# A change to a kernel

A Trainium2 kernel in raw Bass. Each change is traced through the code before it is run; then its result is given, and at the end why.

## The inputs

From the reference program:

~~~python
D_MODEL = 1024
BATCH = 1
SEQ = 1024
DEPTH = 1
N_META = 16
EPS = 1e-6
POOL_WINDOWS = (2, 4, 8, 16)
N_POOL_GROUPS = 4
D_POOL = D_MODEL // 2
POOL_GROUP = D_POOL // N_POOL_GROUPS
N_HEADS = 8
D_LAT = D_MODEL // 8
N_IDX_HEADS = 8
D_IDX = 32
INDEX_SCALE = (N_IDX_HEADS ** -0.5) * (D_IDX ** -0.5)
ATTN_SCALE = D_LAT ** -0.5
Q_BLOCK = 128
TOP_K_MAX = 256
D_CONV = D_MODEL // 2
CONV_WIDTH = 3
N_BRANCH = 3
D_FF = -(-8 * D_MODEL // (3 * 256)) * 256
SPLITS = (D_POOL, N_HEADS * D_LAT, D_LAT, N_IDX_HEADS * D_IDX, D_IDX,
          N_IDX_HEADS, D_CONV, D_CONV, D_CONV, N_BRANCH * D_MODEL)
N_IN = sum(SPLITS)
MEM_LEN = 256
HEAD_DIM = 64
CHUNK = 128
A_GROUPS = 4
A_WIDTH = D_MODEL // 2
A_GROUP_W = A_WIDTH // A_GROUPS
SWA_HEADS = 4
SWA_KV_HEADS = 2
SWA_WIDTH = SWA_HEADS * HEAD_DIM
SWA_KV_WIDTH = SWA_KV_HEADS * HEAD_DIM
WINDOW = 128
MEM_HEADS = 4
MEM_WIDTH = MEM_HEADS * HEAD_DIM
MIX_WIDTH = A_WIDTH + SWA_WIDTH + MEM_WIDTH
N_BUCKETS = 32
NEG = -1e30
def setup_inputs(seed=0):
    out = dict(first_inputs(seed))
    for name, value in second_inputs(seed + 1).items():
        if name != "x":
            out[name + "_2"] = value
    return out
def setup_inputs(seed=0):
    import zlib
    import numpy as np
    out = dict(_drawn_inputs(seed))
    spreads = {}
    factors = {'b_gate': 8.0,
     'kv_norm_g': 3.459,
     'mem_norm_g_2': 8.0,
     'v_norm_g_2': 17.576,
     'v_norm_b_2': 41.808,
     'attn_sinks_2': 129.772,
     'b_spatial_2': 5.51,
     'rel_bias_2': 28.044}
    for name, (base, spread) in spreads.items():
        noise = np.random.default_rng([zlib.crc32(name.encode()), seed]).standard_normal(out[name].shape)
        drawn = base * np.exp(spread * noise) if base else spread * noise
        out[name] = __import__('jax').numpy.asarray(drawn.astype(out[name].dtype))
    for name, factor in factors.items():
        out[name] = (out[name] * factor).astype(out[name].dtype)
    return out
~~~

## The kernel

This version passes the check below. Parts that the changes do not touch are left out, as marked.

~~~python
from contextlib import ExitStack
import numpy as np
import concourse.bass as bass
from concourse import mybir
ALU = mybir.AluOpType
ACT = mybir.ActivationFunctionType
F32 = mybir.dt.float32
F32R = mybir.dt.float32r
P = 128
D = 1024
KD = D // P
S = 1024
META = 16
T = S + META
# ... lines 15 to 18 left out
ATTN_SCALE = P ** -0.5
D_FF = 2816
FC = D_FF // P
BANK = 512
# ... lines 23 to 30 left out
REAL = [(META, BANK), (META + BANK, BANK)]
# ... lines 32 to 34 left out
def block_keys(b):
    return META + P * (b + 1)
# ... lines 37 to 43 left out
def linear_plan():
    panels, tiles = [], []
    def panel(key, n_tiles):
        panels.append(key)
        tiles.extend((key, j) for j in range(n_tiles))
    panels += [("c", 0), ("kw", 0)]
    tiles += [(("c", 0), 0), (("kw", 0), 0), (("c", 0), 1), (("c", 0), 2), (("kw", 0), 1), (("kw", 0), 2)]
    for m in range(2):
        panel(("qi", m), 2)
    tiles.extend((("csum", 0), j) for j in range(3))
    tiles.append((("wtok", 0), 0))
    for m in range(4):
        panel(("u", m), 3)
        if m == 2:
            tiles.extend((("ctok", 0), j) for j in range(3))
# ... lines 59 to 79 left out
    return panels, tiles
# ... lines 81 to 84 left out
        ticks.extend((key, j) for j in range(n))
# ... lines 86 to 120 left out
def build(nc, I, out, scratch):
# ... lines 122 to 154 left out
    def panel_source(key):
        kind, m = key
        cols = {"c": C0, "kw": KI0, "qi": QI0 + P * m, "u": U0 + P * m, "q": Q0 + P * m, "cb": CB0 + P * m,
                "cc": CC0 + P * m, "cu": CU0 + P * m, "g0": G0 + P * m, "g1": G0 + D + P * m, "g2": G0 + 2 * D + P * m}
        if kind in cols:
            w, c = w_in, cols[kind]
        elif kind == "poolw":
# ... lines 162 to 165 left out
    with ExitStack() as ctx:
        at = [1152]
        def place(name, shape, dt, offset=None):
            if offset is None:
                offset = at[0]
                at[0] += -(-int(np.prod(shape[1:])) * 4 // 32) * 32
            return nc.alloc_sbuf_tensor_at(name, shape, dt, offset=offset)
        def sem(name):
            return ctx.enter_context(nc.semaphore(name))
        x_hi = place("x_hi", [P, KD, T], F32R)
        x_lo = place("x_lo", [P, KD, T], F32R)
# ... lines 177 to 182 left out
        c_hi = place("c_hi", [P, T], F32R)
        c_lo = place("c_lo", [P, T], F32R)
        ck_hi = place("ck_hi", [P, 9, P], F32R)
        ck_lo = place("ck_lo", [P, 9, P], F32R)
        RA = at[0]
        at[0] += 4 * 2 * T * 4
        RB = at[0]
        at[0] += KD * S * 4
        ident = place("ident", [P, P], F32)
        ones = place("ones", [P, P], F32)
        vec = place("vec", [P, 89], F32)
        w_tok = place("w_tok", [P, NB, 8], F32)
        ss = place("ss", [P, 9], F32)
        rstd = place("rstd", [P, 9], F32)
# ... lines 197 to 218 left out
        ST = at[0]
        VEC = {}
        rows = 0
        for name in ("norm1_g", "norm2_g", "final_g", "pre_norm_g_2", "post_norm_g_2", "mem_norm_g_2", "b_gate",
                     "pool_scale", "conv_w", "kv_norm_g"):
            VEC[name] = rows
            rows += int(np.prod(I[name].shape)) // P
        def v(name, n):
            return vec[:, VEC[name] + n:VEC[name] + n + 1]
        x_tok = place("x_tok", [P, 9, D], F32, RA)
        qi_hi = place("qi_hi", [P, 2, S], F32R, RA)
# ... lines 230 to 236 stand in the diff
        br_lo = place("br_lo", [P, 4, S], F32R, RA + 16 * S)
        mix = place("mix", [P, KD, S], F32, RB)
        logit = place("logit", [P, 2, 4, T], F32, RA)
        xt_f = place("xt_f", [P, KD, T], F32, 1152 + 2 * KD * T * 4 + 6 * KD * P * 4)
        xtr = place("xtr", [P, 4, BANK], F32, W_RAW + 32 * S)
        vec_rows = place("vec_rows", [P, P], F32, ST)
        junk = place("junk", [P, 2, D], F32, ST + 512)
        relu_s = place("relu_s", [P, 4, BANK], F32, RA + 16 * S + 8 * T)
# ... lines 245 to 251 stand in the diff
        y_s = place("y_s", [P, 2, S], F32, ST + 8 * S)
        mix_s = place("mix_s", [P, 2, BANK], F32, ST + 16 * S)
        cv = place("cv", [P, 6, T], F32, ST)
        q_f = place("q_f", [P, HEADS, P], F32, ST)
        q_hi = place("q_hi", [P, 2, HEADS, P], F32R, ST + 4 * S)
        q_lo = place("q_lo", [P, 2, HEADS, P], F32R, ST + 12 * S)
        o_f = place("o_f", [P, KD, BANK], F32, RB)
        pt_hi = place("pt_hi", [P, 3, BANK], F32R, RB + 16 * S)
        pt_lo = place("pt_lo", [P, 3, BANK], F32R, RB + 22 * S)
        g1h = place("g1h", [P, 2, BANK], F32, RB + 28 * S)
        mh = [place("mh0", [P, KD, BANK], F32, RB), place("mh1", [P, KD, BANK], F32, RA)]
# ... lines 263 to 266 left out
        n_st = [place(f"n_st{q}", [P, BANK], F32, (RA + 28 * S if q < 2 else 1152 + 2 * KD * T * 4 + 6 * KD * P * 4 + 16 * S) + 2 * S * q) for q in range(4)]
# ... lines 268 to 278 left out
        def xb(low, prod, k):
# ... lines 280 to 282 left out
            return (x_lo if low else x_hi)[:, m + k, t0:t0 + BANK]
        SLOTS = 6
        wr_hi = place("wr_hi", [P, SLOTS, BANK], F32R, RA)
        wr_lo = place("wr_lo", [P, SLOTS, BANK], F32R, RA + SLOTS * BANK * 4)
        tw = place("tw", [P, 4, BANK], F32, RA + 2 * SLOTS * BANK * 4)
        rawg = [place("rawg0", [P, 2, BANK], F32, ST + 4 * S), place("rawg1", [P, 2, BANK], F32, RA - 8 * S)]
        rawu = [place("rawu0", [P, 2, BANK], F32, ST + 12 * S), place("rawu1", [P, 2, BANK], F32, RA - 4 * S)]
# ... lines 290 to 294 left out
        def piece(name, m, h):
            return place(name, [P, BANK], F32, RB + 4 * S * m + 2 * S * h)
        a_st = [[[piece(f"a{par}{who}{h}", 4 * par + 2 * who + h, 0) for h in range(2)] for who in range(2)] for par in range(2)]
        a_cmb = [piece(f"ac{k}", k, 1) for k in range(4)]
        def sr(low, s):
            k = s % SLOTS
            if s >= 5 * HJ - 1:
                return (x_lo if low else x_hi)[:, k, BANK:S]
            return x_hi[:, k, 0:BANK] if not low else x_lo[:, k, 0:BANK] if k < 4 else x_hi[:, k + 2, 0:BANK]
        d1 = place("d1", [P, 4, BANK], F32, W_RAW)
        d2 = place("d2", [P, 4, BANK], F32, W_RAW + BLOCK)
        late = [place(f"late{f}", [P, BANK], F32, 1152 + f // 2 * KD * T * 4 + (6 + f % 2) * T * 4 + BANK * 4) for f in range(4)]
        d4 = [late[f][:, :] for f in range(4)]
        acc2 = [[place(f"acc2{st}", [P, BANK], F32, (30 - 12 * st) * S + 1152 + 2 * KD * T * 4 + 6 * KD * P * 4), late[st]] for st in range(2)]
        n_sq2 = [place("n_sqa", [P, 2, BANK], F32, RA + 24 * S), place("n_sqb", [P, 2, BANK], F32, ST + 8 * S)]
        RS = 1152 + 2 * KD * T * 4 + 6 * KD * P * 4
        x2_s = place("x2_s", [P, 4, S], F32, RA + 16 * S)
        memt_hi = place("memt_hi", [P, KD, MEM], F32R, RS)
        memt_lo = place("memt_lo", [P, KD, MEM], F32R, RS + 8 * S)
        vln_lo = place("vln_lo", [P, NB, BANK], F32R, RA + 16 * S)
        vd_hi = place("vd_hi", [P, NB, 2, P], F32R, RA)
        vd_lo = place("vd_lo", [P, NB, 2, P], F32R, RA + 8 * S)
        kd_hi = place("kd_hi", [P, 2, S], F32R, RA + 16 * S)
        kd_lo = place("kd_lo", [P, 2, S], F32R, RA + 24 * S)
        wy = place("wy", [P, NB, BANK], F32, RA)
        mem_junk = place("mem_junk", [P, 2, D], F32, W_RAW + 16 * S)
        av_s = place("av_s", [P, 4, S], F32, RB)
        vln_hi = place("vln_hi", [P, NB, BANK], F32R, RB + 16 * S)
        mq_hi = place("mq_hi", [P, 2, S], F32R, RB)
        mq_lo = place("mq_lo", [P, 2, S], F32R, RB + 8 * S)
        sq_hi = place("sq_hi", [P, 2, S], F32R, RB + 16 * S)
        sq_lo = place("sq_lo", [P, 2, S], F32R, RB + 24 * S)
        x2_tok = place("x2_tok", [P, NB, D], F32, RB)
        yz = place("yz", [P, KD, S], F32, RS)
        mem_tok = place("mem_tok", [P, 2, D], F32, RS + 16 * S)
# ... lines 330 to 336 left out
        o_s = [place(f"o_s{n}", [P, D], F32, ST + (0, 4, 8, 20)[n] * S) for n in range(4)]
        wo_at = [RA + 16 * S, RA + 24 * S] + [RS + 8 * S * n for n in range(4)]
        wo_hi = [place(f"wo_hi{n}", [P, D], F32R, o) for n, o in enumerate(wo_at)]
        wo_lo = [place(f"wo_lo{n}", [P, D], F32R, o + 4 * S) for n, o in enumerate(wo_at)]
# ... lines 341 to 356 left out
        fg_row = place("fg_row", [P, D], F32, ST + 24 * S)
        pg = place("pg", [P, D], F32, ST + 12 * S)
        sq_junk = place("sq_junk", [P, 2, BANK], F32, ST + 16 * S)
        ps = ctx.enter_context(nc.psum_tensor("ps", [P, 8, BANK], F32))
        x_load = [sem(f"x_load{r}") for r in range(9)]
        vec_load, const_ready, vec_full, vec_ready = sem("vec_load"), sem("const_ready"), sem("vec_full"), sem("vec_ready")
        xr_full, xr_dve, xr_act, xts_store = sem("xr_full"), sem("xr_dve"), sem("xr_act"), sem("xts_store")
        raw_load = [sem("raw_load0"), sem("raw_load1")]
        whi_done, wlo_done, lin_full, pair_full = sem("whi_done"), sem("wlo_done"), sem("lin_full"), sem("pair_full")
        sq_done, ms_done, inv_done, rt_done, xs_done = sem("sq_done"), sem("ms_done"), sem("inv_done"), sem("rt_done"), sem("xs_done")
        xt_full, xhi_done, xlo_done = sem("xt_full"), sem("xhi_done"), sem("xlo_done")
        csq_done, craw_done, cms_done, cinv_done = sem("csq_done"), sem("craw_done"), sem("cms_done"), sem("cinv_done")
        crt_done, cn_done, chi_done, clo_done = sem("crt_done"), sem("cn_done"), sem("chi_done"), sem("clo_done")
# ... lines 370 to 373 left out
        u_done, pool_step, pool_sub, pooled_done = sem("u_done"), sem("pool_step"), sem("pool_sub"), sem("pooled_done")
# ... lines 375 to 402 left out
        XGROUPS = [(0, [0, 1, 2, 3], BANK), (BANK, [4, 5, 6, 7], BANK), (2 * BANK, [8], META)]
        def tile_rows(r):
            return P if r < 8 else META
# ... lines 406 to 422 left out
        xl_odd, XL_ODD_0 = xlo_done, 24
# ... lines 424 to 433 left out
        wd_load, WD_LOAD_0 = x_load[0], 32
# ... lines 435 to 438 left out
        raw_pair, RAW_PAIR_0 = x_load[1:3], [16, 16]
        wst_load, WST_LOAD_0 = x_load[3:7], [16, 16, 16, 16]
        sst_load, SST_LOAD_0 = x_load[7:9] + g1_load, [16, 16, 128, 128]
# ... lines 442 to 447 left out
        lnrt_done, LNRT_0 = rt_done, 3
        vlnhi_done, VLNHI_0 = xhi_done, 3 * KD
# ... lines 450 to 477 left out
        ofhi_done, OFHI_0 = vec_ready, 1
        oflo_even, OFLO_EVEN_0 = const_ready, 5
        oflo_odd, OFLO_ODD_0 = vec_full, 1
# ... lines 481 to 483 left out
        vn_sub, VSUB_0 = xs_done, 9
# ... lines 485 to 494 left out
        up_full, UP_0 = xt_full, 24
# ... lines 496 to 522 left out
        def released(key, j):
# ... lines 524 to 534 left out
            s, per = {"c": (craw_done, 3), "kw": (kif_done, 3), "qi": (qilo_done, 2), "csum": (cms_done, 3),
# ... lines 536 to 607 left out
                p = AT2["wout", k]
                return w_hi[:, p % 2, :], w_lo[:, p % 2, :]
            return wo_hi[k - 2][:, :], wo_lo[k - 2][:, :]
        block = ctx.enter_context(nc.Block())
        @block.sync
        def _(sp):
# ... lines 614 to 620 stand in the diff
                    sp.wait_ge(wlo_done, p - 1)
                dst = w_raw[:, p % 2, 0:width(p)]
                sp.dma_start(dst.rearrange("p (k c) -> p k c", c=P) if len(src.shape) == 3 else dst, src).then_inc(raw_load[p % 2], 16)
            w_gu, w_dn = I["w_gate_up"][0], I["w_down"][0]
            def load_pair(n):
                for raw, c in ((rawg, CHUNKS[n] * P), (rawu, CHUNKS[n] * P + D_FF)):
# ... lines 627 to 637 left out
                    sp.wait_ge(gy_done, n - 1)
                h, m = n // KD, n % KD
                sp.dma_start(g1h[:, n % 2, :], g1_scratch[m][:, half(h)]).then_inc(g1_load[n % 2], 16)
            def load_residual(n):
                if n >= 4:
                    sp.wait_ge(h_done, n - 3)
# ... lines 644 to 654 stand in the diff
                    sp.wait_ge(kif_done, 3)
                    for j in range(1, 4):
                        sp.dma_start(ki_f[32 * j:32 * j + 32, :], ki_f[0:32, :]).then_inc(ki_copies, 16)
                kind, m = key
                if kind == "wc" and m >= 4:
# ... lines 660 to 740 left out
            def down_weights(p, j):
                return (w_dn[P * j:P * j + P, 0:BANK], wt_scratch[1, j], wt_scratch[0, j], w_dn[P * (HJ + j):P * (HJ + j) + P, 0:BANK],
                        w_dn[P * (HJ + j):P * (HJ + j) + P, BANK:D], wt_scratch[2, j], wt_scratch[3, j])[p]
# ... lines 744 to 807 left out
        def _(pe):
# ... lines 809 to 828 left out
                    if extra is not None:
                        mm = extra(j, b)
                    mm.then_inc(lin_full, 1)
                    if behind is not None:
                        behind(j, 1)
# ... lines 834 to 875 stand in the diff
                    if k == KD - 1:
# ... lines 877 to 889 stand in the diff
            for j, (t0, w) in enumerate(FULL):
                b = open_tile(TILE_AT[("csum", 0), j])
                pe.wait_ge(csq_done, j + 1)
                pe.matmul(ps[:, b, 0:w], ones[:, :], c_sq[:, t0:t0 + w], start=True, stop=True).then_inc(lin_full, 1)
            b = open_tile(TILE_AT[("wtok", 0), 0])
            pe.wait_ge(kif_done, 3)
            for r in range(NB):
                mm = pe.transpose(ps[:, b, 8 * r:8 * r + 8], w_row[32:40, P * r:P * r + P], ident[32:40, 32:40])
# ... lines 898 to 910 left out
            def scored_product(kind, m, chunks):
# ... lines 912 to 914 left out
                product((kind, m), x_hi, x_lo, chunks, behind=behind)
            for m in range(4):
                scored_product("u", m, FULL)
                if m == 2:
                    pe.wait_ge(cn_done, 1)
                    for j, (t0, tiles, _) in enumerate(XGROUPS):
                        b = open_tile(TILE_AT[("ctok", 0), j])
                        for r in tiles:
                            mm = pe.transpose(ps[0:tile_rows(r), b, P * (r % 4):P * (r % 4) + P], c_sq[:, P * r:P * r + tile_rows(r)], ident[:, :])
# ... lines 924 to 935 left out
            for m in range(KD):
                product(("g0", m), x_hi, x_lo, REAL)
# ... lines 938 to 940 left out
            for m in range(4):
                product(("cc", m), x_hi, x_lo, FULL)
                product(("cu", m), x_hi, x_lo, FULL)
                product(("cb", m), x_hi, x_lo, REAL)
            for m in range(KD):
                product(("g2", m), x_hi, x_lo, REAL)
# ... lines 947 to 963 left out
            def dense(i, parts=(0, 1)):
                key, j = BEHIND[i]
                p, n = PANEL_AT[key], TILE_AT[key, j]
                if 0 in parts:
# ... lines 968 to 970 left out
                    elif i == 3:
                        for before in TILES[n - 4:n]:
                            pe.wait_ge(*released(*before))
                    elif i == 4:
# ... lines 975 to 981 left out
                for k in [k for part in parts for k in range(4 * part, 4 * part + 4)]:
                    for e, (w, r) in enumerate(((w_hi, x_hi), (w_hi, x_lo), (w_lo, x_hi))):
# ... lines 984 to 991 left out
            def turn(g, r):
                blk = GROUPS[g][0]
                n = (CHUNKS_TO[g - 1] if g else 0) + r
                k = META if r == blk + 1 else P
                if n >= 2:
                    pe.wait_ge(ptlo_done, n - 1)
                for h in range(4):
                    mm = pe.transpose(ps[0:k, n % 2, P * h:P * h + P], logit[:, g % 2, h, P * r:P * r + k], ident[:, :])
                mm.then_inc(trans_full, 1)
            def weigh(g, r):
                blk = GROUPS[g][0]
                n = (CHUNKS_TO[g - 1] if g else 0) + r
                k = META if r == blk + 1 else P
# ... lines 1005 to 1007 left out
                elif r == 0 and g >= 1:
# ... lines 1009 to 1013 left out
            for g, (blk, hg) in enumerate(GROUPS):
# ... lines 1015 to 1018 left out
                elif g in AROUND:
# ... lines 1020 to 1039 left out
            for m in range(KD):
                product(("wb1", m), x_hi, x_lo, [(BANK, BANK)])
# ... lines 1042 to 1049 left out
            for h in range(2):
                for m in range(KD):
                    product(("wo%d" % h, m), x_hi, x_lo, [HALF[h]], ready=KD * h if m == 0 else None)
# ... lines 1053 to 1173 left out
            def turn_residual(first):
                for n in range(first, first + 4):
                    r, h = n // 2, n % 2
                    b = upper(("x2", n))
                    for c in range(4):
                        mm = pe.transpose(ps[:, b, P * c:P * c + P], mix[:, 4 * h + c, P * r:P * r + P], ident[:, :])
                    mm.then_inc(up_full, 1)
            def both_panels(j, t0):
# ... lines 1182 to 1185 left out
                for k in range(KD):
                    pe.wait_ge(nlo_odd if k % 2 else nlo_even, 4 * j + k // 2 + 1)
                    for m in range(2):
                        for i, (wt, r) in enumerate(((w_hi, x_hi), (w_hi, x_lo), (w_lo, x_hi))):
# ... lines 1190 to 1196 left out
            linear(("au", 0), 0, x_hi, x_lo, 0, BANK)
# ... lines 1198 to 1201 left out
            for g in range(4):
                mm = pe.transpose(ps[:, b, P * g:P * g + P], w_sp[:, g, :], ident[:, :])
# ... lines 1204 to 1208 left out
            for r in range(2):
                for c in range(2):
                    mm = pe.transpose(ps[:, b, MEM * r + P * c:MEM * r + P * c + P], mv_f[:, c, P * r:P * r + P], ident[:, :])
            mm.then_inc(up_full, 1)
            final_norm_sums(1, 3)
            linear(("au", 1), 0, x_hi, x_lo, 0, BANK)
# ... lines 1215 to 1218 left out
            def turn_values(n):
# ... lines 1220 to 1222 left out
                for c in range(4):
                    mm = pe.transpose(ps[:, b, P * c:P * c + P], av_s[:, m, BANK * h + P * c:BANK * h + P * c + P], ident[:, :])
# ... lines 1225 to 1235 left out
            for m in range(4):
                linear(("av", m), 0, x_hi, x_lo, 0, BANK, (lambda: turn_values(2 * m - 1)) if m else None)
                linear(("av", m), 1, x_hi, x_lo, BANK, BANK)
                turn_values(2 * m)
            linear(("au", 2), 0, x_hi, x_lo, 0, BANK, lambda: turn_values(7))
# ... lines 1241 to 1244 left out
            linear(("au", 2), 1, x_hi, x_lo, BANK, BANK)
            spatial(0)
            linear(("au", 3), 0, x_hi, x_lo, 0, BANK)
            spatial(1)
            spatial(2)
            linear(("au", 3), 1, x_hi, x_lo, BANK, BANK)
            spatial(3)
            spatial(4)
            linear(("sk", 0), 0, x_hi, x_lo, 0, BANK)
            spatial(5)
            spatial(6)
            linear(("sk", 0), 1, x_hi, x_lo, BANK, BANK)
# ... lines 1257 to 1259 left out
            for n in range(2):
                b = upper(("svt", n))
                for c in range(4):
                    mm = pe.transpose(ps[:, b, P * c:P * c + P], sv_f[:, BANK * n + P * c:BANK * n + P * c + P], ident[:, :])
# ... lines 1264 to 1276 left out
            def logits2(n):
# ... lines 1278 to 1280 left out
                elif n == 2:
                    pe.wait_ge(zs_done, ZS_0 + 7)
                elif n >= 3:
# ... lines 1284 to 1292 left out
            def turn2(n):
                pe.wait_ge(pn_done, PN_0 + 4 * n + 4)
                for kc in key_chunks(n):
                    if n >= 1 and (n - 1, kc) in TURN_AT:
                        pe.wait_ge(p2lo_done, P2LO_0 + TURN_AT[n - 1, kc] + 1)
                    for h in range(4):
                        mm = pe.transpose(ps[:, 6 + kc, P * h:P * h + P], p_s[:, n % 2, 2 * (h % 2) + h // 2, P * kc:P * kc + P], ident[:, :])
# ... lines 1300 to 1316 left out
            def z_quarter(n):
# ... lines 1318 to 1324 left out
                for k in range(KD):
                    for i, (wt, r) in enumerate(((w_hi, x_hi), (w_hi, x_lo), (w_lo, x_hi))):
# ... lines 1327 to 1330 left out
            linear(("z", 7), 0, x_hi, x_lo, *HALF[0])
            logits2(1)
            linear(("z", 7), 1, x_hi, x_lo, *HALF[1])
# ... lines 1334 to 1342 left out
            def out_step(half, k, b):
                hi, lo = out_weights(k)
                for i, (y, w) in enumerate(((x_hi, hi), (x_lo, hi), (x_hi, lo))):
# ... lines 1346 to 1363 left out
        def _(act):
# ... lines 1365 to 1374 left out
                act.wait_ge(lin_full, TILE_AT[key, j] + 1)
                return tile_bank(key, j)
            for name, row in VEC.items():
                n = int(np.prod(I[name].shape)) // P
                a = I[name]
# ... lines 1380 to 1418 stand in the diff
                real = max(t0, META)
                act.copy(w_row[32:40, real - META:t0 + w - META], ps[32:40, b, real - t0:w])
                act.copy(ki_f[0:32, t0:t0 + w], ps[0:32, b, 0:w]).then_inc(kif_done, 1)
            split_behind(("kw", 0))
            for m in range(2):
                for j, (t0, w) in enumerate(HALF):
                    b = tile(("qi", m), j)
                    act.copy(qi_hi[:, m, t0:t0 + w], ps[:, b, 0:w]).then_inc(qihi_done, 1)
                split_behind(("qi", m))
            act.wait_ge(ki_copies, 48)
            act.copy(ki_hi[:, :], ki_f[:, :]).then_inc(kihi_done, 1)
# ... lines 1430 to 1439 left out
            for m in range(4):
# ... lines 1441 to 1454 left out
                if m == 2:
                    for j, (t0, tiles, w) in enumerate(XGROUPS):
                        b = tile(("ctok", 0), j)
                        k = tile_rows(tiles[0])
                        act.copy(ck_hi[0:k, tiles[0]:tiles[-1] + 1, :],
                                 ps[0:k, b, 0:P * len(tiles)].rearrange("p (r d) -> p r d", d=P)).then_inc(ckhi_done, 1)
# ... lines 1461 to 1474 left out
            for m in range(KD):
                store("q", m, ACT.Copy, q_copied, q_store, q_scratch, 0.0)
# ... lines 1477 to 1480 left out
            for g in range(4):
                for j, (t0, w) in enumerate(HALF):
# ... lines 1483 to 1486 left out
                    act.activation(mix_s[:, n % 2, :], ps[:, b, :], ACT.Copy, scale=v("pool_scale", g)).then_inc(mixf_done, 1)
# ... lines 1488 to 1506 left out
            for m in range(4):
# ... lines 1508 to 1515 left out
                for tap, slot in ((0, 3), (1, 4), (2, 0)):
                    o = META - 2 + tap
                    act.activation(cv[:, slot, 0:S], cv[:, 2, o:o + S], ACT.Copy, scale=v("conv_w", 4 * tap + m)).then_inc(cv_tap, 1)
# ... lines 1519 to 1532 left out
            def exp(g, h):
                nk = block_keys(GROUPS[g][0])
                act.wait_ge(nm_done, 4 * g + h + 1)
                act.activation(logit[:, g % 2, h, 0:nk], logit[:, g % 2, h, 0:nk], ACT.Exp, bias=neg_max[:, g % 2, h:h + 1],
                               scale=ATTN_SCALE, accum_out=row_sum[:, g % 2, h:h + 1]).then_inc(exp_done, 1)
# ... lines 1538 to 1560 left out
            def high_part(g, r):
                n = (CHUNKS_TO[g - 1] if g else 0) + r
                k = META if r == GROUPS[g][0] + 1 else P
# ... lines 1564 to 1605 left out
            def squares(h, m):
                if m >= 2:
                    act.wait_ge(acca_done, 7 * h + max(m - 2, 1))
                elif h:
# ... lines 1610 to 1693 left out
            def final_squares(z):
                m, h = FINAL[z]
                act.wait_ge(dn_done, 9 + z if z < 8 else 24 if z < 12 else 13 + z)
                for st in range(2):
# ... lines 1698 to 1700 left out
                    act.activation(dst, mix[:, m, half(h)], ACT.Square, scale=v("final_g", m) if st else 1.0).then_inc(sq2_done, 1)
# ... lines 1702 to 1710 left out
            def memory_high_parts():
                for n in range(4):
                    b = up(("mem", n))
                    for c in range(2):
                        act.activation(memt_hi[:, 2 * n + c, :], ps[:, b, MEM * c:MEM * c + MEM], ACT.Copy, scale=v("mem_norm_g_2", 2 * n + c)).then_inc(memhi_done, 1)
# ... lines 1716 to 1817 left out
            def residual(first):
                for n in range(first, first + 4):
# ... lines 1820 to 1825 left out
                    act.activation(x2_s[:, r % 4, BANK * h:BANK * h + BANK], ps[:, b, :], ACT.Copy, scale=nst[:, 4, r:r + 1]).then_inc(x2_copied, 1)
# ... lines 1827 to 1904 left out
            def exps2(n):
# ... lines 1906 to 1910 left out
                for h in range(4):
                    src = ps[:, logit_bank(n) + h // 2, 2 * P * (h % 2) + k0:2 * P * (h % 2) + 2 * P]
                    act.activation(p_s[:, n % 2, h, k0:2 * P], src, ACT.Exp, bias=nm2[:, n % 2, h:h + 1], scale=DH ** -0.5 if kind else 1.0,
# ... lines 1914 to 1987 left out
                act.wait_ge(os_step, 3 * b + 3)
                act.activation(osum[:, 2, b:b + 1], osum[:, 2, b:b + 1], ACT.Sqrt).then_inc(osrt_done, 1)
        @block.vector
        def _(dve):
            def bank(key, j):
# ... lines 1993 to 2020 stand in the diff
                    dve.tensor_tensor(qi_lo[:, m, t0:t0 + w], ps[:, bank(("qi", m), j), :], qi_hi[:, m, t0:t0 + w],
                                      ALU.subtract).then_inc(qilo_done, 1)
            dve.wait_ge(kihi_done, 1)
            dve.tensor_tensor(ki_lo[:, :], ki_f[:, :], ki_hi[:, :], ALU.subtract).then_inc(kilo_done, 1)
            for j, (t0, w) in enumerate(FULL):
# ... lines 2026 to 2031 left out
            dve.scalar_tensor_tensor(out=c_sq[:, :], in0=c_raw[:, :], scalar=v("kv_norm_g", 0), in1=c_rs[:, :],
# ... lines 2033 to 2035 left out
            for j, (t0, tiles, w) in enumerate(XGROUPS):
                k = tile_rows(tiles[0])
                dve.wait_ge(ckhi_done, j + 1)
                dve.tensor_tensor(ck_lo[0:k, tiles[0]:tiles[-1] + 1, :],
                                  ps[0:k, bank(("ctok", 0), j), 0:P * len(tiles)].rearrange("p (r d) -> p r d", d=P),
                                  ck_hi[0:k, tiles[0]:tiles[-1] + 1, :], ALU.subtract).then_inc(cklo_done, 1)
# ... lines 2042 to 2112 left out
            def low_part(g, r):
                n = (CHUNKS_TO[g - 1] if g else 0) + r
                k = META if r == GROUPS[g][0] + 1 else P
# ... lines 2116 to 2127 left out
            def attended(c):
                dve.wait_ge(ofhi_done, OFHI_0 + c + 1)
                dve.tensor_tensor(x_lo[:, c, 0:BANK], o_f[:, c, :], x_hi[:, c, 0:BANK], ALU.subtract).then_inc(oflo_odd, 1)
# ... lines 2131 to 2135 left out
            for g, (blk, hg) in enumerate(GROUPS):
# ... lines 2137 to 2149 left out
                if blk >= 4:
                    dve.wait_ge(ohi_done, g + 1)
                    dve.tensor_tensor(x_lo[:, 4 * hg:4 * hg + 4, P * blk:P * blk + P],
# ... lines 2153 to 2160 left out
            def mixed_low(j, m):
                dve.wait_ge(mhi_done, KD * j + m + 1)
                dve.tensor_tensor(x_lo[:, m, half(j)], mh[j][:, m, :], x_hi[:, m, half(j)], ALU.subtract).then_inc(mlo_done, 1)
# ... lines 2164 to 2172 left out
            def diagonal(which, out_, blocks):
                for b in blocks:
                    dve.tensor_scalar(out_[:, P * b:P * b + P], ident[:, :], nst[:, which, b:b + 1], None, ALU.mult).then_inc(diag_done, 1)
            def combined_weights(n):
# ... lines 2177 to 2181 left out
                elif n == 2:
                    dve.wait_ge(*low_w(10))
                elif n:
# ... lines 2185 to 2210 left out
            def inverse(h):
                c = slice(4 * h, 4 * h + 4)
                dve.wait_ge(stat_full, h + 1)
                dve.tensor_scalar(nst[:, 0, c], ps[:, 7, c], 1.0 / D, EPS, ALU.mult, ALU.add).then_inc(nst_step, 1)
                dve.wait_ge(nst_step, 2 * h + 1)
                dve.reciprocal(nst[:, 1, c], nst[:, 0, c]).then_inc(nst_step, 1)
            def diagonal_half(h):
                dve.wait_ge(nrt_done, h + 1)
                for b in range(4 * h, 4 * h + 4):
                    dve.tensor_scalar(n_diag[:, P * b:P * b + P], ident[:, :], nst[:, 4, b:b + 1], None, ALU.mult).then_inc(diag_done, 1)
# ... lines 2221 to 2326 left out
            def normed_low(q):
                m, (t0, w) = q % KD, HALF[q // KD]
                dve.wait_ge(nhi_done, q + 1)
                dve.tensor_tensor(x_lo[:, m, t0:t0 + w], normed_tile(q), x_hi[:, m, t0:t0 + w], ALU.subtract).then_inc(nlo_odd, 1)
# ... lines 2331 to 2412 left out
            def final_inverse(h, bank_):
                c, step = slice(4 * h, 4 * h + 4), 4 + 3 * h
                dve.wait_ge(stat_full, 2 + h + 1)
                dve.tensor_scalar(nst[:, 0, c], ps[:, bank_, 0:4], 1.0 / D, EPS, ALU.mult, ALU.add).then_inc(nst_step, 1)
# ... lines 2417 to 2419 left out
                dve.scalar_tensor_tensor(out=nst[:, 2, c], in0=ps[:, bank_, 4:8], scalar=1.0 / D, in1=nst[:, 1, c], op0=ALU.mult, op1=ALU.mult).then_inc(mst_step, 1)
# ... lines 2421 to 2448 left out
            for s in range(STEPS):
# ... lines 2450 to 2457 left out
                if s == 3 * HJ + 1:
                    dve.wait_ge(msq_done, 2)
                    dve.tensor_scalar(mem_ss[:, :], mem_ss[:, :], 1.0 / D, EPS, ALU.mult, ALU.add).then_inc(mst_step, 1)
                    dve.wait_ge(mst_step, 1)
                    dve.reciprocal(mem_ss[:, :], mem_ss[:, :]).then_inc(mst_step, 1)
                if s == 3 * HJ + 3:
# ... lines 2464 to 2466 left out
                    dve.tensor_tensor(gfg[:, :], vec[:, VEC["final_g"]:VEC["final_g"] + KD], vec[:, VEC["pre_norm_g_2"]:VEC["pre_norm_g_2"] + KD], ALU.mult).then_inc(mst_step, 1)
# ... lines 2468 to 2543 left out
                dve.tensor_tensor(t, ps[:, ub(("sp", n)), :].rearrange("p (b t) -> p b t", b=4),
                                  bsp[:, g, :].unsqueeze(1).broadcast_to([P, 4, P]), ALU.add).then_inc(sp_sum, 1)
# ... lines 2546 to 2610 left out
            def y_low(m):
                dve.wait_ge(yhi_done, YHI_0 + m + 1)
                dve.tensor_tensor(x_lo[:, m, 0:S], yz[:, m, :], x_hi[:, m, 0:S], ALU.subtract).then_inc(yloa_done, 1)
# ... lines 2614 to 2634 left out
            for b in range(NB):
# ... lines 2636 to 2639 left out
                dve.tensor_scalar(osum[:, 2, b:b + 1], osum[:, 2, b:b + 1], 1.0 / D, EPS, ALU.mult, ALU.add).then_inc(os_step, 1)
# ... lines 2641 to 2651 left out
                dve.tensor_tensor(o_s[b % 4][:, BANK:D], o_s[b % 4][:, BANK:D], x2_tok[:, b, BANK:D], ALU.add).then_inc(oa_done, 1)
        @block.gpsimd
        def _(pool):
            pool.memset(ident[:, :], 0.0).then_inc(const_ready, 1)
# ... lines 2656 to 2681 left out
            def sums(g):
# ... lines 2683 to 2686 left out
                for i in range(g + 1):
# ... lines 2688 to 2690 left out
                    pool.tensor_tensor(dst[:, lead:T], src[:, lead:T], src[:, lead - shift:T - shift], ALU.add).then_inc(pool_step, 1)
                    src, shift = dst, 2 * shift
            def less_itself(g):
                mean = sum_s[:, (g + 1) % 2, 0:S]
                pool.wait_ge(pool_step, SUMS_AT[g] + g + 1)
                pool.tensor_scalar(mean, sum_s[:, g % 2, META:T], 1.0 / 2 ** (g + 1), None, ALU.mult).then_inc(pool_step, 1)
                pool.wait_ge(pool_step, SUMS_AT[g] + g + 2)
                pool.tensor_tensor(mean, mean, u_s[:, g % 2, META:T], ALU.subtract).then_inc(pool_sub, 1)
# ... lines 2699 to 2780 left out
            def attended(c):
                pool.wait_ge(ofhi_done, OFHI_0 + c + 1)
                pool.tensor_tensor(x_lo[:, c, 0:BANK], o_f[:, c, :], x_hi[:, c, 0:BANK], ALU.subtract).then_inc(oflo_even, 1)
# ... lines 2784 to 2810 left out
            def normed_low(q):
                m, (t0, w) = q % KD, HALF[q // KD]
                pool.wait_ge(nhi_done, q + 1)
                pool.tensor_tensor(x_lo[:, m, t0:t0 + w], normed_tile(q), x_hi[:, m, t0:t0 + w], ALU.subtract).then_inc(nlo_even, 1)
# ... lines 2815 to 2966 left out
            def y_low(m):
                pool.wait_ge(yhi_done, YHI_0 + m + 1)
                pool.tensor_tensor(x_lo[:, m, 0:S], yz[:, m, :], x_hi[:, m, 0:S], ALU.subtract).then_inc(ylob_done, 1)
# ... lines 2970 to 2996 left out
    arrays, I = {}, {}
# ... lines 2998 to 3000 left out
        I[name] = nc.dram_tensor(f"in_{name}", a.shape, mybir.dt.from_np(a.dtype), kind="ExternalInput").ap()
# ... lines 3002 to 3013 left out
~~~

## The check

Each version is built for the chip and then run in the instruction-level simulator with its race detector on. The run must end, and the outputs must be finite and agree with the reference within bounds. A version can fail by a data race, a semaphore race, a deadlock, NaN or inf, wrong values, a read of memory that it has not written, or a refusal by the build. The simulator fills memory that was never written with NaN and refuses most reads of bytes that still belong to an earlier tile.

## Change 1, to the kernel above

~~~diff
--- before.py
+++ after.py
@@ -230,7 +230,7 @@
         qi_lo = place("qi_lo", [P, 2, S], F32R, RA + 8 * S)
         ki_hi = place("ki_hi", [P, T], F32R, RA + 16 * S)
         ki_lo = place("ki_lo", [P, T], F32R, RA + 16 * S + 4 * T)
-        ki_f = place("ki_f", [P, T], F32, RA + 16 * S + 8 * T)
+        ki_f = place("ki_f", [P, T], F32, ST + 512)
         pool_hi = place("pool_hi", [P, 4, S], F32R, RB)
         pool_lo = place("pool_lo", [P, 4, S], F32R, RB + 16 * S)
         br_hi = place("br_hi", [P, 4, S], F32R, RA)
@@ -245,7 +245,8 @@
         u_s = place("u_s", [P, 2, T], F32, ST + 8 * T)
         sum_s = place("sum_s", [P, 2, T], F32, ST + 16 * T)
         w_row = place("w_row", [P, S], F32, ST + 24 * T)
-        c_raw = place("c_raw", [P, T], F32, RA + 16 * S + 12 * T)
+        c_raw = place("c_raw", [P, T], F32, ST + 20 * S)
+        x_rows = [place(f"x_rows{r}", [P, D], F32, RB + 4 * S + 4 * S * r if r < 7 else ST + 12 * S + 4 * S * (r - 7)) for r in range(9)]
         c_rs = place("c_rs", [P, T], F32, RB + 20 * S)
         c_sq = place("c_sq", [P, T], F32, RB + 32 * S - 4 * T)
         stage = place("stage", [P, 2, S], F32, ST)
@@ -614,7 +615,7 @@
             meta, x = I["meta"], I["x"][0]
             sp.dma_start(x_tok[0:META, 0, :], meta).then_inc(x_load[0], 16)
             sp.dma_start(x_tok[META:P, 0, :], x[0:P - META, :]).then_inc(x_load[0], 16)
-            for r in range(1, 9):
+            def load_rows(r):
                 sp.dma_start(x_tok[0:tile_rows(r), r, :], x[P * r - META:P * r - META + tile_rows(r), :]).then_inc(x_load[r], 16)
             def load(p, src):
                 if p >= 2:
@@ -644,11 +645,16 @@
                 h, m = n // KD, n % KD
                 sp.dma_start(xtr[:, n % 4, :], xt_scratch[m][:, META + BANK * h:META + BANK * h + BANK]).then_inc(xt_load[n % 4], 16)
             QUERIES_AT = {("g1", 4): 1, ("g1", 5): 2, ("g1", 6): 3, ("g1", 7): 4, ("wb0", 1): 5, ("wb0", 2): 6}
+            for r in range(1, 4):
+                load_rows(r)
             for p, key in enumerate(PANELS):
                 load(p, panel_source(key))
-                if key == ("qi", 0):
-                    sp.wait_ge(xr_dve, 12)
-                    sp.wait_ge(xr_act, 5)
+                if p == 0:
+                    for r in range(4, 9):
+                        load_rows(r)
+                if key == ("qi", 1):
+                    sp.wait_ge(xr_dve, 9)
+                    sp.wait_ge(xr_act, 8)
                     for c in range(KD):
                         sp.dma_start(xt_scratch[c], xt_f[:, c, :]).then_inc(xts_store, 16)
                 if key == ("qi", 1):
@@ -834,42 +840,37 @@
             pe.wait_ge(const_ready, 5)
             pe.wait_ge(vec_load, 16 * 10)
             pe.transpose(ps[:, 7, 0:rows], vec_rows[0:rows, :], ident[0:rows, 0:rows]).then_inc(vec_full, 1)
-            def raw_turn(g):
-                for r in XGROUPS[g][1]:
-                    pe.wait_ge(x_load[r], 32 if r == 0 else 16)
-                    for c in range(KD):
-                        if r == 0 and c == KD - 1:
-                            pe.wait_ge(vec_ready, 1)
-                        if r == 4:
-                            pe.wait_ge(xr_dve, c + 1)
-                        mm = pe.transpose(ps[:, c, P * (r % 4):P * (r % 4) + P], x_tok[:, r, P * c:P * c + P], ident[:, :])
-                        if r % 4 == 3:
-                            mm.then_inc(xr_full, 1)
-            raw_turn(0)
-            raw_turn(1)
-            pe.wait_ge(x_load[8], 16)
-            pe.wait_ge(xr_act, 4)
-            for c in range(KD):
-                mm = pe.transpose(ps[:, 3, META * c:META * c + META], x_tok[0:META, 8, P * c:P * c + P], ident[0:META, 0:META])
-            mm.then_inc(xr_full, 1)
             def turned(n):
                 t0, tiles, w = XGROUPS[n // KD]
                 c = n % KD
                 pe.wait_ge(xs_done, tiles[-1] + 1)
                 if n >= 4:
                     pe.wait_ge(xlo_done, n - 3)
-                else:
-                    pe.wait_ge(xr_dve, KD + n + 1)
+                elif n == 3:
+                    pe.wait_ge(vec_ready, 1)
                 for r in tiles:
                     k = tile_rows(r)
-                    mm = pe.transpose(ps[:, 4 + n % 4, P * (r % 4):P * (r % 4) + k], x_tok[0:k, r, P * c:P * c + P], ident[0:k, 0:k])
+                    mm = pe.transpose(ps[:, 4 + n % 4, P * (r % 4):P * (r % 4) + k], x_rows[r][0:k, P * c:P * c + P], ident[0:k, 0:k])
                 mm.then_inc(xt_full, 1)
+            def raw_turned(i):
+                n = 3 * KD + i
+                if i < 4:
+                    pe.wait_ge(xlo_done, n - 3)
+                else:
+                    pe.wait_ge(xr_act if i % 2 else xr_dve, (i - 4) // 2 + 1)
+                if i < 16:
+                    for r in XGROUPS[i // KD][1]:
+                        mm = pe.transpose(ps[:, 4 + n % 4, P * (r % 4):P * (r % 4) + P], x_tok[:, r, P * (i % KD):P * (i % KD) + P], ident[:, :])
+                else:
+                    for c in range(KD):
+                        mm = pe.transpose(ps[:, 4 + n % 4, META * c:META * c + META], x_tok[0:META, 8, P * c:P * c + P], ident[0:META, 0:META])
+                mm.then_inc(xr_full, 1)
             def first_tile(kind, j, group, between=None):
                 p = PANEL_AT[kind, 0]
                 pe.wait_ge(wlo_done, p + 1)
-                pe.wait_ge(xlo_done, KD * group + KD)
                 b, (t0, n) = open_tile(TILE_AT[(kind, 0), j]), FULL[j]
                 for k in range(KD):
+                    pe.wait_ge(xlo_done, KD * group + k + 1)
                     for i, (w, r) in enumerate(((w_hi, x_hi), (w_hi, x_lo), (w_lo, x_hi))):
                         mm = pe.matmul(ps[:, b, 0:n], w[:, p % 2, P * k:P * k + P], r[:, k, t0:t0 + n],
                                        start=k == 0 and i == 0, stop=k == KD - 1 and i == 2)
@@ -877,13 +878,14 @@
                         mm.then_inc(lin_full, 1)
                     if between is not None:
                         between(k)
-            for n in range(12):
+            for n in range(4):
                 turned(n)
-            first_tile("c", 0, 0, lambda k: turned(12 + k // 2) if k % 2 else None)
-            first_tile("kw", 0, 0, lambda k: turned(16 + k))
-            first_tile("c", 1, 1)
-            first_tile("c", 2, 2)
-            first_tile("kw", 1, 2)
+            first_tile("c", 0, 0, lambda k: turned(4 + k) if k < 4 else None)
+            first_tile("kw", 0, 0, lambda k: turned(8 + k))
+            first_tile("c", 1, 1, lambda k: turned(16 + k))
+            first_tile("c", 2, 2, lambda k: raw_turned(k))
+            first_tile("kw", 1, 2, lambda k: raw_turned(8 + k))
+            raw_turned(16)
             first_tile("kw", 2, 2)
             for m in range(2):
                 product(("qi", m), x_hi, x_lo, REAL)
@@ -1380,39 +1382,49 @@
                 a = a.rearrange("(n p) -> n p", p=P) if len(a.shape) == 1 else (
                     a[0].rearrange("(n p) -> n p", p=P) if len(a.shape) == 2 else a[0].rearrange("t (n p) -> (t n) p", p=P))
                 act.dma_start(vec_rows[row:row + n, :], a).then_inc(vec_load, 16)
-            act.wait_ge(vec_full, 1)
-            act.copy(vec[:, :], ps[:, 7, 0:rows]).then_inc(vec_ready, 1)
             def squared(r):
                 k = tile_rows(r)
                 act.wait_ge(x_load[r], 32 if r == 0 else 16)
                 if r >= 2:
                     act.wait_ge(sq_done, r - 1)
                 act.activation(junk[0:k, r % 2, :], x_tok[0:k, r, :], ACT.Square, accum_out=ss[0:k, r:r + 1]).then_inc(sq_done, 1)
-            for gi, (t0, tiles, w) in enumerate(XGROUPS):
+            def root_of_rows(gi):
+                tiles = XGROUPS[gi][1]
+                k = tile_rows(tiles[0])
                 for r in tiles:
                     squared(r)
-                if gi == 1:
-                    for c in range(4):
-                        act.wait_ge(xr_full, KD + c + 1)
-                        act.copy(xt_f[:, c, BANK:2 * BANK], ps[:, c, :]).then_inc(xr_act, 1)
-                k = tile_rows(tiles[0])
                 act.wait_ge(inv_done, gi + 1)
                 act.activation(rstd[0:k, tiles[0]:tiles[-1] + 1], rstd[0:k, tiles[0]:tiles[-1] + 1], ACT.Sqrt).then_inc(rt_done, 1)
-            act.wait_ge(xr_full, 2 * KD + 1)
-            act.copy(xt_f[:, :, 2 * BANK:T], ps[:, 3, 0:P].rearrange("p (c t) -> p c t", t=META)).then_inc(xr_act, 1)
+            def scaled_high(n):
+                t0, tiles, w = XGROUPS[n // KD]
+                act.wait_ge(xt_full, n + 1)
+                act.activation(x_hi[:, n % KD, t0:t0 + w], ps[:, 4 + n % 4, 0:w], ACT.Copy, scale=v("norm1_g", n % KD)).then_inc(xhi_done, 1)
+            def raw_copied(i):
+                act.wait_ge(xr_full, i + 1)
+                act.copy(xt_f[:, i % KD, BANK * (i // KD):BANK * (i // KD) + BANK], ps[:, 4 + i % 4, :]).then_inc(xr_act, 1)
+            root_of_rows(0)
+            act.wait_ge(vec_full, 1)
+            act.copy(vec[:, :], ps[:, 7, 0:rows]).then_inc(vec_ready, 1)
             split(0)
+            root_of_rows(1)
+            act.wait_ge(vec_ready, 1)
+            for n in range(4):
+                scaled_high(n)
             split(1)
-            act.wait_ge(vec_ready, 1)
-            n = 0
-            for t0, tiles, w in XGROUPS:
-                for c in range(KD):
-                    act.wait_ge(xt_full, n + 1)
-                    act.activation(x_hi[:, c, t0:t0 + w], ps[:, 4 + n % 4, 0:w], ACT.Copy, scale=v("norm1_g", c)).then_inc(xhi_done, 1)
-                    n += 1
+            for n in range(4, 8):
+                scaled_high(n)
+            root_of_rows(2)
+            for n in range(8, 24):
+                scaled_high(n)
             for j, (t0, w) in enumerate(FULL):
+                if j == 2:
+                    for i in range(1, 8, 2):
+                        raw_copied(i)
                 b = tile(("c", 0), j)
                 act.activation(c_sq[:, t0:t0 + w], ps[:, b, 0:w], ACT.Square).then_inc(csq_done, 1)
                 act.copy(c_raw[:, t0:t0 + w], ps[:, b, 0:w]).then_inc(craw_done, 1)
+            for i in range(9, 16, 2):
+                raw_copied(i)
             split_behind(("c", 0))
             for j, (t0, w) in enumerate(FULL):
                 b = tile(("kw", 0), j)
@@ -1993,28 +2005,42 @@
                 return tile_bank(key, j)
             dve.wait_ge(rb_const, 2)
             dve.memset(relb[32:33, :], NEG).then_inc(rb_const, 1)
-            for gi, (t0, tiles, w) in enumerate(XGROUPS):
-                for c in ((range(KD), range(4, KD), ())[gi]):
-                    dve.wait_ge(xr_full, KD * gi + c + 1)
-                    dve.tensor_copy(xt_f[:, c, t0:t0 + w], ps[:, c, :]).then_inc(xr_dve, 1)
+            def row_factors(gi):
+                tiles = XGROUPS[gi][1]
                 k = tile_rows(tiles[0])
                 a, z = tiles[0], tiles[-1] + 1
                 dve.wait_ge(sq_done, z)
                 dve.tensor_scalar(ss[0:k, a:z], ss[0:k, a:z], 1.0 / D, EPS, ALU.mult, ALU.add).then_inc(ms_done, 1)
                 dve.wait_ge(ms_done, gi + 1)
                 dve.reciprocal(rstd[0:k, a:z], ss[0:k, a:z]).then_inc(inv_done, 1)
-                dve.wait_ge(rt_done, gi + 1)
-                dve.wait_ge(xr_full, KD * gi + KD if gi < 2 else 2 * KD + 1)
-                for r in tiles:
-                    dve.tensor_scalar(x_tok[0:k, r, :], x_tok[0:k, r, :], rstd[0:k, r:r + 1], None, ALU.mult).then_inc(xs_done, 1)
-            n = 0
+            def scaled_row(r):
+                k = tile_rows(r)
+                dve.wait_ge(rt_done, r // 4 + 1)
+                dve.tensor_scalar(x_rows[r][0:k, :], x_tok[0:k, r, :], rstd[0:k, r:r + 1], None, ALU.mult).then_inc(xs_done, 1)
+            def scaled_low(n):
+                t0, tiles, w = XGROUPS[n // KD]
+                dve.wait_ge(xhi_done, n + 1)
+                dve.scalar_tensor_tensor(out=x_lo[:, n % KD, t0:t0 + w], in0=ps[:, 4 + n % 4, 0:w], scalar=v("norm1_g", n % KD),
+                                         in1=x_hi[:, n % KD, t0:t0 + w], op0=ALU.mult, op1=ALU.subtract).then_inc(xlo_done, 1)
+            row_factors(0)
+            for r in range(4):
+                scaled_row(r)
+            row_factors(1)
             dve.wait_ge(vec_ready, 1)
-            for t0, tiles, w in XGROUPS:
-                for c in range(KD):
-                    dve.wait_ge(xhi_done, n + 1)
-                    dve.scalar_tensor_tensor(out=x_lo[:, c, t0:t0 + w], in0=ps[:, 4 + n % 4, 0:w], scalar=v("norm1_g", c),
-                                             in1=x_hi[:, c, t0:t0 + w], op0=ALU.mult, op1=ALU.subtract).then_inc(xlo_done, 1)
-                    n += 1
+            for n in range(KD):
+                scaled_low(n)
+                if n % 2:
+                    scaled_row(4 + n // 2)
+            row_factors(2)
+            scaled_row(8)
+            for n in range(KD, 3 * KD):
+                scaled_low(n)
+            for i in range(0, 17, 2):
+                dve.wait_ge(xr_full, i + 1)
+                if i < 16:
+                    dve.tensor_copy(xt_f[:, i % KD, BANK * (i // KD):BANK * (i // KD) + BANK], ps[:, 4 + i % 4, :]).then_inc(xr_dve, 1)
+                else:
+                    dve.tensor_copy(xt_f[:, :, 2 * BANK:T], ps[:, 4, 0:P].rearrange("p (c t) -> p c t", t=META)).then_inc(xr_dve, 1)
             for m in range(2):
                 for j, (t0, w) in enumerate(HALF):
                     dve.wait_ge(qihi_done, 2 * m + j + 1)
~~~

### Trace

1. The diff in order.
   - `ki_f` moves to ST+512.
   - `c_raw` moves to ST+20S, and `x_rows` is new (RB+4S up, and ST+12S).
   - SP issues rows 1..3, panel 0, then rows 4..8. The `xt_scratch` stores move behind panel ("qi",1) and wait for `xr_dve` 9 and `xr_act` 8.
   - PE drops the early raw transposes. `turned` reads `x_rows`, `raw_turned` is added, and `first_tile` waits per k.
   - ACT is reordered into `root_of_rows`, `scaled_high` and `raw_copied`.
   - DVE is reordered into `row_factors`, `scaled_row`, `scaled_low` and raw copies.

2. Bytes: does `x_rows` touch `x_tok`? RB = RA + 4·2·1040·4 = RA+33280. `x_tok` is 9·4096 = 36864 bytes, so it ends at RB+3584. `x_rows[0]` starts at RB+4096, and row 6 ends at RB+32768, the end of the region. Rows 7 and 8 fill ST+12288..20480. `junk` ends at ST+8704, `c_raw` is ST+20480..24640, and `w_row` starts at ST+24960. These are disjoint.

3. `ki_f` occupies ST+512..4672, over `junk`. `junk` is last written by `squared(8)`. ACT then waits for `inv_done` 3, which DVE posts after `sq_done` 9, so that write is complete before ACT copies into `ki_f`. Closed.

4. `c_sq` is at RB+28608, over `x_rows[5]` and `x_rows[6]`. Could ACT write it while PE still transposes them? Those rows are read by `turned(8..15)`, in kw tile 0, after c tile 0 finishes. ACT reaches `c_sq` only after `for n in range(8, 24): scaled_high(n)`, whose last trip waits for `xt_full` 24. All row transposes are done. `c_rs` at RB+20S comes later still.

5. First trips. DVE `row_factors(0)` waits for `sq_done` 4, and ACT takes `inv_done` 1, then posts `rt_done` 1. DVE scales rows 0..3, giving `xs_done` 4, so `turned(0..3)` may run. Bank 7 first held the vector transpose, and `elif n == 3: pe.wait_ge(vec_ready, 1)` covers it. ACT copies `vec` after its first root, which depends on no PE transpose of x. ACT posts `rt_done` 2 before `scaled_high(0)`, so `scaled_row(4)` cannot block.

6. Middle trips. c tile 0 interleaves `turned(4..7)`, needing `xlo_done` 1..4. DVE's eighth `scaled_low` leads to row 7 and `xs_done` 8, which lets `turned(8)` run in kw tile 0. Before `scaled_high(8)` ACT needs `inv_done` 3. DVE posts it in `row_factors(2)` after `scaled_low(7)`, so no circle forms. `turned(15)` needs `xlo_done` 12, produced from transposes up to n=11. c tile 1 at k=7 needs `xlo_done` 16, from `turned(15)` already issued. `turned(23)` needs `xlo_done` 20, also already reachable.

7. Raw transposes. i=0 uses n=24, bank 4, and waits for `xlo_done` 21, the last reader of that bank (n=20). i=3 waits for 24. i=4 waits for `xr_dve` 1 (copy 0), i=5 for `xr_act` 1 (copy 1), and i=15 for `xr_act` 6 (copy 11). i=16 uses bank 4 and waits for `xr_dve` 7, the copy of i=12. Each wait names the bank's previous reader.

8. Do ACT and PE circle in the raw part? `raw_copied(1)` follows c tile 1, which PE completes before c tile 2. i=9 in kw tile 1 needs `xr_act` 3, posted from copies 1, 3, 5 before ACT waits for c tile 2. i=11 and later need copies 7, 9, 11; copies 9 and 11 follow c tile 2, already finished by PE. kw tile 2 may need `kif_done` 1 for its bank. ACT reaches that after `raw_copied(15)`, and PE issues `raw_turned(15)` before kw tile 2. No cycle.

9. Do the raw banks 4..7 meet an open matmul tile? kw tile 1 has tile index 4. The bank function is among the omitted lines. The printed `TILES[n - 4:n]` release loop fits a four-bank ring of 0..3, in which index 4 returns to bank 0. This is not settled by a printed line, though nothing printed contradicts it.

10. Final counts: DVE copies i=0,2,..,16, which is 9. ACT copies odd i=1..15, which is 8. The SP waits match. Panel 3 loads once panel 2 is split, after ACT's copies; the stores then precede the `kif_done` wait. `xr_full` ends at 17, formerly 8+8+1 = 17. The totals of `xr_dve` and `xr_act` change from 12 and 5; a later reuse with a base would sit in omitted lines, and none is printed.

11. `x_tok` is now kept raw. `qi_hi`, `qi_lo` and `ki_hi` overwrite it after qi tiles or later. PE issues those after `raw_turned(16)`, and the Trainium skill's TensorE page says MATMULs complete in program order, so `lin_full` covers the reads.

12. `c_raw` now overlaps `sum_s`, which spans ST+16640..24960. DVE reads `c_raw` for the `kv_norm_g` product; Pool writes `sum_s` in `sums(0)` after panel u 0. Is the read first? ACT's c-norm square root and `u_done` lie in omitted lines, as do Pool's waits. PE waits for `cn_done` 1 only at m=2. In time, u 0 comes after csum and wtok and takes three tiles of 24 matmuls, so the read comes well ahead. A formal order depends on unseen waits.

13. `u_s` covers `x_rows[7]` and part of row 8, but follows all transposes. `stage` covers `ki_f` and is written for q after the u panels. DVE's `ki_lo` precedes its `cms_done` releases, which gate PE's later tiles and so ACT.

14. Operands: all PSUM reads are by ACT or DVE, the raw transposes write fp32, and the last copy reads 128 columns as 8×16 into `xt_f[:, :, 1024:1040]`. Legal and fully written.

15. No printed line yields a certain fault. The riskiest new placement is `c_raw` under `sum_s`, a possible race whose deciding lines are not printed. The riskiest traced access is `c_sq` over `x_rows`, closed by the `xt_full` 24 wait. The forecast is a pass, with a race as the main alternative.

Verdict before the run: it passes the check (chance of passing: 73 in 100).

### Result

The version failed with a data race.

~~~text
RaceCondition: Single-core race (core 0)
READ(c_raw_107) without proper synchronization with prior op WRITE(sum_s_105) which is Pool instruction #21, but this READ is only synchronized with Pool instructions through #19.
Prior Instruction I-21805 :  PL TensorTensor wait:S[u_done]>=3 out=[dt.float32@sum_s_105_set+1:[[2080, 128], [1, 1039]]] in=[dt.float32@u_s_104_set+1:[[2080, 128], [1, 1039]], dt.float32@u_s_104_set:[[2080, 128], [1, 1039]]] op=AluOpType.add  update:S[pool_step]++1
Current Instruction I-17857 : DVE TensorScalarPtr wait:S[craw_done]>=3 out=[dt.float32@c_sq_118_set:[[1040, 128], [1, 1040]]] in=[dt.float32@c_raw_107_set:[[1040, 128], [1, 1040]], dt.float32@vec_61_set+88:[[89, 128], [1, 1]], dt.float32@c_rs_117_set:[[1040, 128], [1, 1040]]] op0=AluOpType.mult reverse0=False op1=AluOpType.mult reverse1=False apply_transpose=False is_tensor_scalar_addr=False is_scalar_tensor_tensor=True is_tensor_tensor_scan=False negate_second_output=False  update:S[cn_done]++1
~~~

## Trying a fix

Step 12 found this place: the first `pool_step` add, waiting only on `u_done` 3, writes `sum_s` slot 0 to ST+20800, 320 bytes into `c_raw`, unordered with the `cn_done` product's read. Pool must wait for that product; `sums` start covers both slots, keeping the new placement.

~~~diff
--- before.py
+++ after.py
@@ -2707,4 +2707,5 @@
             split_behind(("qi", 1))
             def sums(g):
+                pool.wait_ge(cn_done, 1)
                 pool.wait_ge(u_done, 3 * (g + 1))
                 if g >= 1:
~~~

`cn_done` is posted by the instruction that reads `c_raw`, so Pool's writes to either `sum_s` slot follow it. The risk is a circle: ACT's third `u_s` copy likely waits for Pool, so its `c` root must come earlier, and that line is left out. PE needs `cn_done` only after panel u 2. Changed totals of `xr_dve` and `xr_act` could still hide a second fault. A pass is likelier. Chance of passing: 77 in 100.

The patched version passed the check.

The run confirms that the race is gone and that no deadlock follows, so the left-out order of ACT, which the forecast guessed at, allows the wait; the patched version was not run on a chip. The patch cures the fault. It gives up any overlap of Pool's sums with the `c` norm before `cn_done`. A place for `c_raw` clear of `sum_s` would be another cure. The changed totals did no harm here.

## Why change 1 failed

The deciding rule is that engines run in parallel unless a semaphore orders them. The Trainium skill's architecture page calls unsynced access to the same memory a real hazard. A chip could therefore read sums as `c_raw` (not run). Before the change no order was needed: `c_raw` ended at RA+33024, below RB and away from `sum_s`.

The trace in hindsight. Step 12 found the right pair but let it go: "so the read comes well ahead". That is a timing estimate, and the message lists the write first. The estimate counted PE's work but not ACT's c-norm square root, which this read must wait for.

The printed code showed that the move made an overlap where there was none, and that the diff gives Pool no new wait. The printed PE wait for `cn_done` comes two u panels after u panel 0. The last step ranked a race as the main alternative and `c_raw` under `sum_s` as the riskiest placement, but still forecast a pass. With an overlap made by the move and no chain found to order it, it should have forecast this race.

Step 2 is right about the ranges it lists, but its list leaves out `sum_s`, which step 12 compared with `c_raw`. Step 10 is off on one point: panel ("qi", 1) is p = 3 and waits for `wlo_done` 2, which by `pe.wait_ge(wlo_done, p + 1)` means that panel 1 is split, not panel 2. The first `kw` tile waits for that split and comes before every raw transpose, so the load need not come after ACT's raw copies either; only the stores wait for those. The patched version keeps that order of loads and stores, so it is no fault.

To carry over. When a buffer moves onto bytes that another engine will write later, find the semaphore chain from the last read of the old data to the first write of the new. An estimate that the read comes well ahead does not close the race.
